# A change to a kernel

A Trainium2 kernel in Tile. Each change is traced through the code before it is run; then its result is given, and at the end why.

## The inputs

From the reference program:

~~~python
D_MODEL = 1024
BATCH = 1
SEQ = 512
DEPTH = 2
D_FF = 2816
N_SUB = 3
W_A = D_MODEL // 2
W_B = D_MODEL // 2
H_A = 8
DH_A = W_A // H_A
G_B = 8
DG_B = W_B // G_B
CONV_A = 4
CONV_B = 31
LRU_C = 8.0
W_C = D_MODEL
H_C = 8
DH_C = W_C // H_C
CHUNK = 128
EPS = 1e-6
kernel_name = "hybrid_rglru_conformer_gmlp_block"
_first_inputs = setup_inputs
_narrow_inputs = setup_inputs
~~~

The reference program's inputs, by name, type and shape:

~~~text
x: float32 [1, 512, 1024]
c: float32 [1, 1024]
ada_w: float32 [2, 1024, 9216]
ada_b: float32 [2, 9216]
norm_pre: float32 [2, 3, 1024]
norm_post: float32 [2, 3, 1024]
ffn_w13: float32 [2, 2, 1024, 5632]
ffn_w2: float32 [2, 2, 2816, 1024]
ab_w_in: float32 [1, 1024, 2048]
a_conv_w: float32 [1, 4, 512]
a_conv_b: float32 [1, 512]
a_gate_w: float32 [1, 8, 64, 128]
a_gate_b: float32 [1, 8, 128]
a_lam: float32 [1, 512]
b_conv_w: float32 [1, 31, 512]
b_conv_b: float32 [1, 512]
b_norm_g: float32 [1, 512]
b_norm_b: float32 [1, 512]
ab_w_out: float32 [1, 1024, 1024]
c_w_in: float32 [1, 1024, 2048]
c_b_in: float32 [1, 2048]
c_norm_g: float32 [1, 1024]
c_norm_b: float32 [1, 1024]
c_w_s: float32 [1, 8, 128, 128]
c_b_s: float32 [1, 8, 128]
c_w_out: float32 [1, 1024, 1024]
~~~

## The kernel

This version passes the check below.

~~~python
from contextlib import ExitStack
import concourse.bass as bass
import concourse.tile as tile
from concourse import mybir
from concourse._compat import with_exitstack
F32 = mybir.dt.float32
F32R = mybir.dt.float32r
I32 = mybir.dt.int32
AF = mybir.ActivationFunctionType
ALU = mybir.AluOpType
ADD, SUB, MUL, MAX, MIN = ALU.add, ALU.subtract, ALU.mult, ALU.max, ALU.min
P = 128
D = 1024
T = 512
KT = D // P
DFF = 2816
CHUNKS = ((0, 7), (7, 14), (14, 22))
NPAIR = 22
EPS = 1e-6
NTAIL = 6
HALVES = ((0, 256), (256, 512))
_VEC = [
    ("ada_b", 144), ("pre", 48), ("post", 48), ("acw", 16), ("acb", 4), ("lam", 4), ("gbr", 4), ("gbi", 4),
    ("bcw", 124), ("bcb", 4), ("bng", 4), ("bnb", 4), ("cbu", 8), ("cng", 8), ("cnb", 8),
]
_OFF = {}
_n = 0
for _name, _w in _VEC:
    _OFF[_name] = (_n, _w)
    _n += _w
NVEC = _n
@with_exitstack
def trunk_kernel(ctx: ExitStack, tc: tile.TileContext, a: dict, out: bass.AP):
    nc = tc.nc
    V, S, PE, G = nc.vector, nc.scalar, nc.tensor, nc.gpsimd
    cst = ctx.enter_context(tc.tile_pool(name="cst", bufs=1))
    sb = ctx.enter_context(tc.tile_pool(name="sb", bufs=1))
    ps = ctx.enter_context(tc.tile_pool(name="ps", bufs=1, space=bass.MemoryType.PSUM))
    uid = [0]
    def nm(base):
        uid[0] += 1
        return f"{base}_{uid[0]}"
    def t_tmp(w=T):
        return sb.tile([P, w], F32, tag="tmp", bufs=7, name=nm("tmp"))
    def t_small(w):
        return sb.tile([P, w], F32, tag=f"small{w}", bufs=4, name=nm("sm"))
    def t_hid(dt=F32):
        return sb.tile([P, T], dt, tag="hid", bufs=17, name=nm("hid"))
    def t_y():
        return sb.tile([P, T], F32, tag="y", bufs=8, name=nm("y"))
    def t_raw():
        return sb.tile([P, 1024], F32, tag="raw", bufs=4, name=nm("raw"))
    def t_mm(shape=(P, T)):
        return ps.tile(list(shape), F32, tag="mm", bufs=6, name=nm("mm"))
    def t_st():
        return ps.tile([P, T], F32, tag="st", bufs=2, name=nm("st"))
    cb = cst.tile([P, D], F32, name="cb")
    nc.sync.dma_start(cb, a["c"].partition_broadcast(P))
    vec = cst.tile([P, NVEC], F32, name="vec")
    nc.sync.dma_start(vec, a["vec"])
    def vc(name, i=0, w=None):
        o, n = _OFF[name]
        return vec[:, o + i : o + i + (n - i if w is None else w)]
    ones = cst.tile([P, P], F32, name="ones")
    V.memset(ones, 1.0)
    ident = cst.tile([P, P], F32, name="ident")
    G.affine_select(
        out=ident, in_=ones, pattern=[[-1, P]], compare_op=ALU.is_equal, fill=0.0, base=0, channel_multiplier=1
    )
    th0 = t_raw()
    S.activation(th0, cb, AF.Tanh, scale=0.5)
    V.scalar_tensor_tensor(cb, th0, 1.0, cb, op0=ADD, op1=MUL)
    V.tensor_scalar(cb, cb, 0.5, None, op0=MUL)
    modc = cst.tile([P, 144], F32, name="modc")
    drv = cst.tile([P, 144], F32, name="drv")
    def dcol(ph, typ, f, w=1):
        o = ph * 24 + typ * 8 + f
        return drv[:, o : o + w]
    def ada_block(ph, typ, f):
        i = ph * 24 + typ * 8 + f
        w = t_raw()
        nc.sync.dma_start(w, a["ada_w"][i])
        V.scalar_tensor_tensor(w, w, 1.0, cb, op0=MUL, op1=MUL, accum_out=modc[:, i : i + 1])
    def ada_fin(ph, typ, f, w):
        i = ph * 24 + typ * 8 + f
        m = modc[:, i : i + w]
        d = dcol(ph, typ, f, w)
        n = ph * 8 + f
        if typ == 0:
            V.tensor_tensor(d, m, vc("ada_b", i, w), op=ADD)
            return
        V.tensor_tensor(m, m, vc("ada_b", i, w), op=ADD)
        V.scalar_tensor_tensor(d, m, 1.0, vc("pre" if typ == 1 else "post", n, w), op0=ADD, op1=MUL)
        if typ == 2 and ph % 3 != 1:
            V.tensor_scalar(d, d, 0.5, None, op0=MUL)
    def ada_jobs(ph, typs):
        jobs = []
        for typ in typs:
            for f in range(KT):
                def job(typ=typ, f=f):
                    ada_block(ph, typ, f)
                    if f == KT - 1:
                        ada_fin(ph, typ, 0, KT)
                jobs.append(job)
        return jobs
    bg = []
    def run_bg(n=1):
        for _ in range(n):
            if bg:
                bg.pop(0)()
    def load_w(src, cols):
        raw = t_raw()
        nc.sync.dma_start(raw[:, :cols], src)
        wh = sb.tile([P, 1024], F32R, tag="wh", bufs=8, name=nm("wh"))
        wl = sb.tile([P, 1024], F32R, tag="wl", bufs=8, name=nm("wl"))
        S.activation(wh[:, :cols], raw[:, :cols], AF.Copy)
        V.tensor_tensor(wl[:, :cols], raw[:, :cols], wh[:, :cols].bitcast(F32), op=SUB)
        return wh, wl
    def split(hi, lo, src, scale=None):
        if scale is None:
            S.activation(hi, src, AF.Copy)
            V.tensor_tensor(lo, src, hi.bitcast(F32), op=SUB)
        else:
            S.activation(hi, src, AF.Copy, scale=scale)
            V.scalar_tensor_tensor(lo, src, scale, hi.bitcast(F32), op0=MUL, op1=SUB)
    def mm3(o, w, c0, hi, lo, start, stop, shared=False):
        wh, wl = w[0][:, c0 : c0 + P], w[1][:, c0 : c0 + P]
        PE.matmul(o, lhsT=wl, rhs=hi, start=start, stop=False, skip_group_check=shared)
        PE.matmul(o, lhsT=wh, rhs=hi, start=False, stop=False, skip_group_check=shared)
        PE.matmul(o, lhsT=wh, rhs=lo, start=False, stop=stop, skip_group_check=shared)
    def rsqrt(y, v):
        w = v.shape[1]
        V.tensor_single_scalar(y.bitcast(I32), v.bitcast(I32), 1, op=ALU.logical_shift_right)
        V.tensor_scalar(y.bitcast(I32), y.bitcast(I32), -1.0, float(0x5F3759DF), op0=MUL, op1=ADD)
        V.tensor_scalar(v, v, -0.5, None, op0=MUL)
        q = t_small(w)
        for _ in range(3):
            V.tensor_tensor(q, y, y, op=MUL)
            V.tensor_tensor(q, q, v, op=MUL)
            V.scalar_tensor_tensor(y, q, 1.5, y, op0=ADD, op1=MUL)
    def rms_bcast(acc, w):
        n = w // P
        st = t_st()
        for i in range(n):
            PE.matmul(st[:, i : i + 1], lhsT=acc[:, i * P : (i + 1) * P], rhs=ones[:, 0:1], start=True, stop=True)
        v = t_small(n)
        V.tensor_scalar(v, st[:, :n], 1.0 / D, EPS, op0=MUL, op1=ADD)
        y = t_small(n)
        rsqrt(y, v)
        bc = t_st()
        for i in range(n):
            PE.matmul(
                bc[:, i * P : (i + 1) * P], lhsT=y[:, i : i + 1].to_broadcast([P, P]), rhs=ident, start=True, stop=True
            )
        return bc[:, :w]
    xs = [cst.tile([P, T], F32, name=f"x{f}") for f in range(KT)]
    hh = [cst.tile([P, T], F32R, name=f"hh{f}") for f in range(KT)]
    hl = [cst.tile([P, T], F32R, name=f"hl{f}") for f in range(KT)]
    for f in range(KT):
        nc.sync.dma_start(xs[f], a["x"][f])
    class SumSq:
        def __init__(self, w):
            self.w = w
            self.acc = None
        def add(self, src):
            if self.acc is None:
                self.acc = sb.tile([P, self.w], F32, tag="acc", bufs=2, name=nm("acc"))
                S.activation(self.acc, src, AF.Square)
                return
            t = t_tmp(self.w)
            S.activation(t, src, AF.Square)
            V.tensor_tensor(self.acc, self.acc, t, op=ADD)
    def pre_h(ph, f, bc, lo, hi):
        t = t_tmp(hi - lo)
        V.scalar_tensor_tensor(t, xs[f][:, lo:hi], dcol(ph, 1, f), bc, op0=MUL, op1=MUL)
        S.activation(hh[f][:, lo:hi], t, AF.Identity, bias=dcol(ph, 0, f))
        V.scalar_tensor_tensor(
            hl[f][:, lo:hi], t, dcol(ph, 0, f), hh[f][:, lo:hi].bitcast(F32), op0=ADD, op1=SUB
        )
    def chain(ph, ys, ssq, lo, hi, last):
        bc = rms_bcast(ssq.acc, hi - lo)
        sq = SumSq(hi - lo)
        for f in range(KT):
            t = t_tmp(hi - lo)
            V.scalar_tensor_tensor(t, ys[f][:, lo:hi], dcol(ph, 2, f), bc, op0=MUL, op1=MUL)
            V.tensor_tensor(xs[f][:, lo:hi], xs[f][:, lo:hi], t, op=ADD)
            if last:
                nc.sync.dma_start(out[f * P : (f + 1) * P, lo:hi], xs[f][:, lo:hi])
            else:
                sq.add(xs[f][:, lo:hi])
        if last:
            return
        bc = rms_bcast(sq.acc, hi - lo)
        for f in range(KT):
            pre_h(ph + 1, f, bc, lo, hi)
    class PairHead:
        def __init__(self, src, evac):
            self.src, self.evac_pair = src, evac
            self.w = {}
            self.banks = {}
        def units(self, ks):
            for k in ks:
                self.w[k] = load_w(self.src[k], 768)
        def alloc(self, lo, hi):
            if hi - lo == T:
                prs = [(t_mm(), t_mm()) for _ in range(3)]
                self.banks[lo] = [(g[:, :], u[:, :]) for g, u in prs]
                return False
            prs = [t_mm((P, 2, 256)) for _ in range(3)]
            self.banks[lo] = [(t[:, 0, :], t[:, 1, :]) for t in prs]
            return True
        def mm_k(self, k, lo, hi, shared):
            for p in range(3):
                for s in range(2):
                    mm3(
                        self.banks[lo][p][s], self.w[k], (2 * p + s) * P, hh[k][:, lo:hi], hl[k][:, lo:hi],
                        start=(k == 0 and not (shared and s == 1)), stop=(k == KT - 1), shared=shared,
                    )
        def mm(self, lo, hi):
            shared = self.alloc(lo, hi)
            for k in range(KT):
                self.mm_k(k, lo, hi, shared)
        def evac(self, lo, hi):
            for p in range(3):
                self.evac_pair(p, *self.banks[lo][p], lo, hi)
    class FFN:
        def __init__(self, ph, n):
            self.ph = ph
            self.r, self.w2 = a[f"w13r{n}"], [a[f"w2{c}{n}"] for c in range(3)]
            self.hid = {}
            self.head = PairHead(a[f"w13h{n}"], self.evac)
        def evac(self, j, g, u, lo, hi):
            if j not in self.hid:
                self.hid[j] = (t_hid(F32R), t_hid(F32R))
            h, l = self.hid[j]
            t = t_tmp(hi - lo)
            S.activation(t, g, AF.Tanh, scale=0.5)
            V.scalar_tensor_tensor(t, t, 1.0, g, op0=ADD, op1=MUL)
            V.scalar_tensor_tensor(t, t, 0.5, u, op0=MUL, op1=MUL)
            split(h[:, lo:hi], l[:, lo:hi], t)
        def pair(self, j):
            wg = load_w(self.r[2 * (j - 3)], 1024)
            g = t_mm()
            for k in range(KT):
                mm3(g, wg, k * P, hh[k], hl[k], k == 0, k == KT - 1)
            run_bg()
            wu = load_w(self.r[2 * (j - 3) + 1], 1024)
            u = t_mm()
            for k in range(KT):
                mm3(u, wu, k * P, hh[k], hl[k], k == 0, k == KT - 1)
            self.evac(j, g, u, 0, T)
        def down(self, c, f, w, lo, hi):
            j0, j1 = CHUNKS[c]
            o = t_mm((P, hi - lo))
            for j in range(j0, j1):
                h, l = self.hid[j]
                mm3(o, w, (j - j0) * P, h[:, lo:hi], l[:, lo:hi], j == j0, j == j1 - 1)
            if c == 0:
                S.activation(self.ys[f][:, lo:hi], o, AF.Copy)
            else:
                V.tensor_tensor(self.ys[f][:, lo:hi], self.ys[f][:, lo:hi], o, op=ADD)
        def w2_unit(self, c, f):
            j0, j1 = CHUNKS[c]
            return load_w(self.w2[c][f], (j1 - j0) * P)
        def rest(self):
            self.ys = [t_y() for _ in range(KT)]
            self.ssq = [SumSq(256) for _ in range(2)]
            for c, (j0, j1) in enumerate(CHUNKS):
                for j in range(max(j0, 3), j1):
                    self.pair(j)
                for f in range(KT if c < 2 else KT - NTAIL):
                    w = self.w2_unit(c, f)
                    self.down(c, f, w, 0, T)
                    if f % 3 == 1:
                        run_bg()
                    if c == 2:
                        for i, (lo, hi) in enumerate(HALVES):
                            self.ssq[i].add(self.ys[f][:, lo:hi])
            self.wt = {f: self.w2_unit(2, f) for f in range(KT - NTAIL, KT)}
        def tail(self, i):
            lo, hi = HALVES[i]
            for f in range(KT - NTAIL, KT):
                self.down(2, f, self.wt[f], lo, hi)
                self.ssq[i].add(self.ys[f][:, lo:hi])
    class Proj:
        def rest_proj(self):
            self.ys = [None] * KT
            self.ssq = [SumSq(256) for _ in range(2)]
            for f in range(KT - NTAIL):
                w = load_w(self.wo[f], 1024)
                self.one(f, w, 0, T)
                for i, (lo, hi) in enumerate(HALVES):
                    self.ssq[i].add(self.ys[f][:, lo:hi])
            self.wt = {f: load_w(self.wo[f], 1024) for f in range(KT - NTAIL, KT)}
        def one(self, f, w, lo, hi):
            o = t_mm((P, hi - lo))
            for k in range(KT):
                mm3(o, w, k * P, self.pr[k][0][:, lo:hi], self.pr[k][1][:, lo:hi], k == 0, k == KT - 1)
            if self.ys[f] is None:
                self.ys[f] = t_y()
            S.activation(self.ys[f][:, lo:hi], o, AF.Copy)
        def tail(self, i):
            lo, hi = HALVES[i]
            for f in range(KT - NTAIL, KT):
                self.one(f, self.wt[f], lo, hi)
                self.ssq[i].add(self.ys[f][:, lo:hi])
    def feat(src, w, c0=0):
        o = t_mm()
        for k in range(KT):
            mm3(o, w, c0 + k * P, hh[k], hl[k], k == 0, k == KT - 1)
        return o
    class MixAB(Proj):
        def __init__(self, ph):
            self.ph = ph
            self.wo = a["ab_out"]
            self.v = {}
            self.pr = [None] * KT
            self.head = PairHead(a["ab_h"], self.evac)
        def evac(self, j, val, gate, lo, hi):
            if j not in self.v:
                self.v[j] = t_y()
            t = t_tmp(hi - lo)
            S.activation(t, gate, AF.Tanh, scale=0.5)
            V.scalar_tensor_tensor(self.v[j][:, lo:hi], t, 1.0, val, op0=ADD, op1=MUL)
        def consts(self):
            self.bw = cst.tile([P, 124], F32, name="bw")
            V.tensor_scalar(self.bw, vc("bcw"), 0.5, None, op0=MUL)
            self.hb = cst.tile([P, 4], F32, name="hb")
            V.tensor_scalar(self.hb, vc("bnb"), 0.5, None, op0=MUL)
            self.grp = cst.tile([P, 2], F32, name="grp")
            V.memset(self.grp, 0.0)
            V.memset(self.grp[0:64, 0:1], 1.0 / 64)
            V.memset(self.grp[64:128, 1:2], 1.0 / 64)
            blk = t_tmp(P)
            V.memset(blk, 0.0)
            V.memset(blk[0:64, 0:64], 1.0 / 64)
            V.memset(blk[64:128, 64:128], 1.0 / 64)
            self.cen = cst.tile([P, P], F32, name="cen")
            V.tensor_tensor(self.cen, ident, blk, op=SUB)
            self.decay()
        def decay(self):
            lam = vc("lam")
            k = lambda n: cst.tile([P, 4], F32, name=n)
            x, n, r, e, q, s = k("dx"), k("dn"), k("dr"), k("de"), k("dq"), k("ds")
            it = cst.tile([P, 4], I32, name="di")
            S.activation(x, lam, AF.Abs)
            V.tensor_scalar(x, x, 87.0, None, op0=MIN)
            V.tensor_scalar(n, x, 1.4426950408889634, 12582912.0, op0=MUL, op1=ADD)
            V.tensor_scalar(n, n, 12582912.0, None, op0=SUB)
            V.scalar_tensor_tensor(r, n, -0.693359375, x, op0=MUL, op1=ADD)
            V.scalar_tensor_tensor(r, n, 2.12194440e-4, r, op0=MUL, op1=ADD)
            V.tensor_scalar(r, r, -1.0, None, op0=MUL)
            coef = [1.0 / 5040, 1.0 / 720, 1.0 / 120, 1.0 / 24, 1.0 / 6, 0.5, 1.0, 1.0]
            V.tensor_scalar(e, r, coef[0], coef[1], op0=MUL, op1=ADD)
            for c in coef[2:]:
                V.tensor_tensor(e, e, r, op=MUL)
                V.tensor_scalar(e, e, c, None, op0=ADD)
            V.tensor_scalar(n, n, -1.0, 127.0, op0=MUL, op1=ADD)
            V.tensor_copy(it, n)
            V.tensor_single_scalar(it, it, 23, op=ALU.logical_shift_left)
            V.tensor_tensor(e, e, it.bitcast(F32), op=MUL)
            V.tensor_scalar(s, e, 2.0, None, op0=ADD)
            V.reciprocal(s, s)
            V.tensor_tensor(s, s, e, op=MUL)
            V.tensor_tensor(q, s, s, op=MUL)
            V.tensor_scalar(r, q, 1.0 / 17, 1.0 / 15, op0=MUL, op1=ADD)
            for c in (13, 11, 9, 7, 5, 3, 1):
                V.tensor_tensor(r, r, q, op=MUL)
                V.tensor_scalar(r, r, 1.0 / c, None, op0=ADD)
            V.tensor_tensor(r, r, s, op=MUL)
            V.tensor_scalar(n, lam, -1.0, 0.0, op0=MUL, op1=MAX)
            V.scalar_tensor_tensor(r, r, 2.0, n, op0=MUL, op1=ADD)
            self.chalf = k("dch")
            V.tensor_scalar(self.chalf, r, 4.0, None, op0=MUL)
            self.cneg = k("dcn")
            V.tensor_scalar(self.cneg, r, -8.0, None, op0=MUL)
        def conv31(self, j):
            v = self.v[j]
            o = t_hid()
            w = lambda s: self.bw[:, j * 31 + 30 - s : j * 31 + 31 - s]
            S.activation(o, v, AF.Identity, bias=vc("bcb", j, 1), scale=w(0))
            for s in range(1, 31):
                V.scalar_tensor_tensor(o[:, s:], v[:, : T - s], w(s), o[:, s:], op0=MUL, op1=ADD)
            return o
        def norm_b(self, j, o):
            c = t_mm()
            PE.matmul(c, lhsT=self.cen, rhs=o, start=True, stop=True)
            cs = t_tmp()
            S.activation(cs, c, AF.Copy)
            sq = t_tmp()
            S.activation(sq, c, AF.Square)
            st = t_st()
            for i in range(4):
                PE.matmul(
                    st[:, 2 * i : 2 * i + 2], lhsT=sq[:, i * P : (i + 1) * P], rhs=self.grp, start=True, stop=True
                )
            v8 = t_small(8)
            V.tensor_scalar(v8, st[:, :8], EPS, None, op0=ADD)
            y8 = t_small(8)
            rsqrt(y8, v8)
            ex = t_tmp()
            V.tensor_copy(
                ex.rearrange("p (i c) -> p i c", c=64), y8.unsqueeze(2).to_broadcast([P, 8, 64])
            )
            bc = t_st()
            for i in range(4):
                PE.matmul(
                    bc[:, i * P : (i + 1) * P], lhsT=ex[:, i * P : (i + 1) * P], rhs=ident, start=True, stop=True
                )
            n = t_tmp()
            V.scalar_tensor_tensor(n, cs, vc("bng", j, 1), bc, op0=MUL, op1=MUL)
            t = t_tmp()
            S.activation(t, n, AF.Tanh, bias=self.hb[:, j : j + 1], scale=0.5)
            S.activation(n, n, AF.Identity, bias=vc("bnb", j, 1))
            V.scalar_tensor_tensor(n, t, 1.0, n, op0=ADD, op1=MUL)
            h, l = t_hid(F32R), t_hid(F32R)
            split(h, l, n, scale=0.5)
            self.pr[4 + j] = (h, l)
        def conv4(self, j, o):
            x = t_y()
            w = lambda s: vc("acw", j * 4 + 3 - s, 1)
            V.tensor_scalar(x, o, w(0), vc("acb", j, 1), op0=MUL, op1=ADD)
            for s in range(1, 4):
                V.scalar_tensor_tensor(x[:, s:], o[:, : T - s], w(s), x[:, s:], op0=MUL, op1=ADD)
            return x
        def gates(self, j, x):
            gr, gi = t_mm(), t_mm()
            PE.matmul(gr, lhsT=self.gw[0][:, j * P : (j + 1) * P], rhs=x, start=True, stop=True)
            PE.matmul(gi, lhsT=self.gw[1][:, j * P : (j + 1) * P], rhs=x, start=True, stop=True)
            r, i = t_tmp(), t_tmp()
            S.activation(r, gr, AF.Sigmoid, bias=vc("gbr", j, 1))
            S.activation(i, gi, AF.Sigmoid, bias=vc("gbi", j, 1))
            V.tensor_tensor(x, i, x, op=MUL)
            return r
        def recur(self, j, x, r, ga):
            t = t_tmp()
            S.activation(t, r, AF.Tanh, scale=self.chalf[:, j : j + 1])
            S.activation(r, r, AF.Exp, scale=self.cneg[:, j : j + 1])
            V.scalar_tensor_tensor(t, r, 1.0, t, op0=ADD, op1=MUL)
            V.tensor_scalar(r, t, -1.0, 1.0, op0=MUL, op1=ADD)
            V.scalar_tensor_tensor(t, t, 2.0, t, op0=SUB, op1=MUL)
            V.tensor_scalar(t, t, -1.0, 1e-30, op0=MUL, op1=MAX)
            S.activation(t, t, AF.Sqrt)
            V.tensor_tensor(t, t, x, op=MUL)
            V.tensor_tensor_scan(x, r, t, 0.0, op0=MUL, op1=ADD)
            V.tensor_tensor(x, x, ga, op=MUL)
            h, l = t_hid(F32R), t_hid(F32R)
            split(h, l, x)
            self.pr[j] = (h, l)
        def rest(self):
            self.gw = [t_hid(), t_hid()]
            for i in range(2):
                nc.sync.dma_start(self.gw[i], a["gate_w"][:, i * T : (i + 1) * T])
            wv = load_w(a["ab_r"][0], 1024)
            val = feat(None, wv)
            wg = load_w(a["ab_r"][1], 1024)
            gate = feat(None, wg)
            self.evac(3, val, gate, 0, T)
            x, r, ga = {}, {}, {}
            acc = {}
            for j in range(4):
                o = feat(None, load_w(a["ab_r"][2 + j], 1024))
                x[j] = self.conv4(j, o)
                r[j] = self.gates(j, x[j])
            for j in range(4):
                o = feat(None, load_w(a["ab_r"][6 + j], 1024))
                ga[j] = t_hid()
                S.activation(ga[j], o, AF.Gelu_apprx_tanh)
                self.recur(j, x[j], r[j], ga[j])
            for j in range(4):
                acc[j] = self.conv31(j)
                self.norm_b(j, acc[j])
            self.rest_proj()
    class MixC(Proj):
        def __init__(self, ph):
            self.ph = ph
            self.wo = a["c_out"]
            self.head = self
            self.w = {}
            self.banks = {}
            self.v = {}
            self.pr = [None] * KT
        def units(self, ks):
            for k in ks:
                self.w[k] = load_w(a["c_v"][k], 1024)
        def mm(self, lo, hi):
            toks = range(lo // P, hi // P)
            for fh in range(2):
                for t in toks:
                    self.banks[t, fh] = None
            order = [(fh, toks) for fh in range(2)]
            groups = [[(t, fh) for t in toks for fh in range(2)]] if lo == 0 else [
                [(t, fh) for t in toks] for fh in range(2)]
            for grp in groups:
                for g in grp:
                    self.banks[g] = t_mm()
                for k in range(KT):
                    wh, wl = self.w[k]
                    for t, fh in grp:
                        o = self.banks[t, fh]
                        h, l = hh[k][:, t * P : (t + 1) * P], hl[k][:, t * P : (t + 1) * P]
                        c = slice(fh * T, (fh + 1) * T)
                        PE.matmul(o, lhsT=h, rhs=wl[:, c], start=(k == 0), stop=False)
                        PE.matmul(o, lhsT=h, rhs=wh[:, c], start=False, stop=False)
                        PE.matmul(o, lhsT=l, rhs=wh[:, c], start=False, stop=(k == KT - 1))
        def consts(self):
            self.bias = t_raw()
            nc.sync.dma_start(self.bias, a["c_bv"].partition_broadcast(P))
            bs = t_raw()
            nc.sync.dma_start(bs, a["c_bs"].partition_broadcast(P))
            self.ws = [t_hid(), t_hid()]
            self.e = [t_hid(), t_hid()]
            for i in range(2):
                raw = t_tmp()
                nc.sync.dma_start(raw, a["c_ws"][:, i * T : (i + 1) * T])
                G.affine_select(
                    out=self.ws[i], in_=raw, pattern=[[0, 4], [1, P]], compare_op=ALU.is_ge, fill=0.0, base=0,
                    channel_multiplier=-1,
                )
                rs = t_st()
                PE.matmul(rs, lhsT=ones, rhs=self.ws[i], start=True, stop=True)
                for h in range(4):
                    c = slice(h * P, (h + 1) * P)
                    V.scalar_tensor_tensor(
                        self.e[i][:, c], rs[:, c], vc("cnb", 4 * i + h, 1), bs[:, i * T + h * P : i * T + (h + 1) * P],
                        op0=MUL, op1=ADD,
                    )
        def evac(self, lo, hi):
            for t in range(lo // P, hi // P):
                stats = t_small(12)
                for fh in range(2):
                    self.v[t, fh] = t_hid()
                    v = self.v[t, fh]
                    V.tensor_tensor(v, self.banks[t, fh], self.bias[:, fh * T : (fh + 1) * T], op=ADD)
                    S.activation(v, v, AF.Gelu_apprx_tanh)
                    V.bn_stats(stats[:, 6 * fh : 6 * fh + 6], v)
                mv = t_small(2)
                V.bn_aggr(mv, stats)
                ve = t_small(1)
                V.tensor_scalar(ve, mv[:, 1:2], EPS, None, op0=ADD)
                y = t_small(1)
                rsqrt(y, ve)
                for fh in range(2):
                    v = self.v[t, fh]
                    V.tensor_scalar(v, v, mv[:, 0:1], y, op0=SUB, op1=MUL)
        def mixed(self, j, u):
            o = t_mm()
            i, c = j // 4, (j % 4) * P
            for t in range(4):
                PE.matmul(
                    o[:, t * P : (t + 1) * P], lhsT=self.v[t, i][:, c : c + P], rhs=self.ws[i][:, c : c + P],
                    start=True, stop=True,
                )
            m = t_tmp()
            V.scalar_tensor_tensor(
                m.rearrange("p (i c) -> p i c", c=P), o.rearrange("p (i c) -> p i c", c=P), vc("cng", j, 1),
                self.e[i][:, c : c + P].unsqueeze(1).to_broadcast([P, 4, P]), op0=MUL, op1=ADD,
            )
            V.tensor_tensor(m, m, u, op=MUL)
            h, l = t_hid(F32R), t_hid(F32R)
            split(h, l, m)
            self.pr[j] = (h, l)
        def rest(self):
            u = {}
            for j in range(KT):
                o = feat(None, load_w(a["c_u"][j], 1024))
                u[j] = t_y()
                S.activation(u[j], o, AF.Gelu_apprx_tanh, bias=vc("cbu", j, 1))
                if j >= 1:
                    self.mixed(j - 1, u[j - 1])
            self.mixed(KT - 1, u[KT - 1])
            self.rest_proj()
    phases = [FFN(0, 0), MixAB(1), FFN(2, 1), FFN(3, 2), MixC(4), FFN(5, 3)]
    ssq = SumSq(T)
    for f in range(KT):
        ssq.add(xs[f])
    bc = rms_bcast(ssq.acc, T)
    bcs = t_tmp()
    S.activation(bcs, bc, AF.Copy)
    ph = phases[0]
    ph.head.alloc(0, T)
    for f in range(KT):
        ada_block(0, 1, f)
        ada_fin(0, 1, f, 1)
        ada_block(0, 0, f)
        ada_fin(0, 0, f, 1)
        ph.head.units([f])
        pre_h(0, f, bcs, 0, T)
        ph.head.mm_k(f, 0, T, False)
    ph.head.evac(0, T)
    bg.extend(ada_jobs(0, (2,)))
    for n, ph in enumerate(phases):
        last = n == len(phases) - 1
        if not last:
            bg.extend(ada_jobs(n + 1, (1, 0, 2)))
        ph.rest()
        run_bg(100)
        if not last:
            nxt = phases[n + 1]
            if hasattr(nxt, "consts"):
                nxt.consts()
            nxt.head.units(range(2))
        ph.tail(0)
        chain(n, ph.ys, ph.ssq[0], 0, 256, last)
        ph.tail(1)
        if last:
            chain(n, ph.ys, ph.ssq[1], 256, 512, last)
            break
        nxt.head.units(range(2, KT))
        nxt.head.mm(0, 256)
        chain(n, ph.ys, ph.ssq[1], 256, 512, last)
        nxt.head.evac(0, 256)
        nxt.head.mm(256, 512)
        nxt.head.evac(256, 512)
def _lay_out(i):
    import numpy as np
    i = {k: np.asarray(v) for k, v in i.items()}
    col = lambda v: np.ascontiguousarray(v).reshape(-1, P).T
    o = {}
    o["x"] = i["x"][0].T.reshape(KT, P, T)
    o["c"] = i["c"]
    o["ada_w"] = i["ada_w"].transpose(0, 2, 1).reshape(144, P, D)
    gb = i["a_gate_b"][0]
    taps = lambda w: w[0].reshape(w.shape[1], 4, P).transpose(2, 1, 0).reshape(P, -1)
    o["vec"] = np.concatenate(
        [
            col(i["ada_b"]), col(i["norm_pre"]), col(i["norm_post"]), taps(i["a_conv_w"]), col(i["a_conv_b"]),
            col(i["a_lam"]), col(gb[:, :64]), col(gb[:, 64:]), taps(i["b_conv_w"]), col(i["b_conv_b"]),
            col(i["b_norm_g"]), col(i["b_norm_b"]), col(i["c_b_in"][0, :D]), col(i["c_norm_g"]), col(i["c_norm_b"]),
        ],
        axis=1,
    )
    def kmajor(w, tiles):
        k = w.reshape(w.shape[0] // P, P, w.shape[1] // P, P)
        return k[:, :, tiles].reshape(k.shape[0], P, len(tiles) * P)
    def mmajor(w, tiles):
        k = w.reshape(w.shape[0] // P, P, w.shape[1] // P, P)
        return k[:, :, tiles].transpose(2, 1, 0, 3).reshape(len(tiles), P, k.shape[0] * P)
    for n in range(4):
        w13, w2 = i["ffn_w13"][n // 2, n % 2], i["ffn_w2"][n // 2, n % 2]
        o[f"w13h{n}"] = kmajor(w13, [0, 22, 1, 23, 2, 24])
        o[f"w13r{n}"] = mmajor(w13, [t for j in range(3, NPAIR) for t in (j, j + NPAIR)])
        for c, (j0, j1) in enumerate(CHUNKS):
            o[f"w2{c}{n}"] = mmajor(w2[j0 * P : j1 * P], list(range(KT)))
    w = i["ab_w_in"][0]
    o["ab_h"] = kmajor(w, [8, 12, 9, 13, 10, 14])
    o["ab_r"] = mmajor(w, [11, 15, 4, 5, 6, 7, 0, 1, 2, 3])
    o["ab_out"] = mmajor(i["ab_w_out"][0], list(range(KT)))
    gw = np.zeros((P, 8, P), np.float32)
    for h in range(8):
        s = slice((h % 2) * 64, (h % 2) * 64 + 64)
        gw[s, h // 2, s] = i["a_gate_w"][0, h, :, :64]
        gw[s, 4 + h // 2, s] = i["a_gate_w"][0, h, :, 64:]
    o["gate_w"] = gw.reshape(P, 1024)
    w = i["c_w_in"][0]
    o["c_v"] = kmajor(w, list(range(8, 16)))
    o["c_u"] = mmajor(w, list(range(8)))
    o["c_out"] = mmajor(i["c_w_out"][0], list(range(KT)))
    o["c_ws"] = i["c_w_s"][0].transpose(2, 0, 1).reshape(P, 1024)
    o["c_bv"] = i["c_b_in"][:, D:]
    o["c_bs"] = i["c_b_s"].reshape(1, D)
    return {k: np.ascontiguousarray(v) for k, v in o.items()}
def kernel(**inputs):
    import numpy as _np
    import concourse.bacc as _bacc
    import concourse.tile as _tile
    from concourse import mybir as _mybir
    from concourse.bass_utils import run_bass_kernel_spmd as _run
    nc = _bacc.Bacc("TRN2", target_bir_lowering=False, num_devices=1)
    arrays, args = {}, {}
    for name, v in _lay_out(inputs).items():
        arrays[f"in_{name}_dram"] = v
        args[name] = nc.dram_tensor(
            f"in_{name}_dram", v.shape, _mybir.dt.from_np(v.dtype), kind="ExternalInput"
        ).ap()
    out = nc.dram_tensor("out_0_dram", (D, T), F32, kind="ExternalOutput").ap()
    with _tile.TileContext(nc) as tc:
        trunk_kernel(tc, args, out)
    r = _run(nc, [arrays], core_ids=[0])
    return _np.ascontiguousarray(r.results[0]["out_0_dram"].T)[None]
~~~

## The check

Each version is built for the chip and then run in the instruction-level simulator with its race detector on. The run must end, and the outputs must be finite and agree with the reference within bounds. A version can fail by a data race, a semaphore race, a deadlock, NaN or inf, wrong values, a read of memory that it has not written, or a refusal by the build. The simulator fills memory that was never written with NaN and refuses most reads of bytes that still belong to an earlier tile. Tile gives a tile its slot at its first write; tiles of one tag take their slots in the order in which the code first writes them, while other ready work may be reordered; a deadlock over slots is found when the kernel is built. The race detector takes semaphore waits and drains, with what follows from them, as order. Queue order serves between TensorE's matmuls and transposes, except in the row-tile case below; on another engine it does not order a compute instruction's write after an earlier compute instruction's read, whatever the distance. It also counts as data races, when nothing orders them, two engines on one PSUM bank and 32-partition quadrant, reads included; two matmuls from different row tiles of one tiling mode into one bank and quadrant; and two Pool instructions in which different Q7 cores both read or both write the same 16 partitions, the cores being counted from each operand's start partition. A wait on an engine's compute instruction covers its earlier compute instructions. Most reads of SBUF or PSUM bytes last written under another tensor's name are refused, padding included.

## Change 1, to the kernel above

~~~diff
--- before.py
+++ after.py
@@ -18,6 +18,8 @@
 NPAIR = 22
 EPS = 1e-6
 NTAIL = 6
+AT1 = (0, 1, 5)
+AT2 = (0, 2, 6)
 HALVES = ((0, 256), (256, 512))
 _VEC = [
     ("ada_b", 144), ("pre", 48), ("post", 48), ("acw", 16), ("acb", 4), ("lam", 4), ("gbr", 4), ("gbi", 4),
@@ -33,6 +35,7 @@
 def trunk_kernel(ctx: ExitStack, tc: tile.TileContext, a: dict, out: bass.AP):
     nc = tc.nc
     V, S, PE, G = nc.vector, nc.scalar, nc.tensor, nc.gpsimd
+    ctx.enter_context(tc.manual_schedule(engines={nc.tensor.engine}))
     cst = ctx.enter_context(tc.tile_pool(name="cst", bufs=1))
     sb = ctx.enter_context(tc.tile_pool(name="sb", bufs=1))
     ps = ctx.enter_context(tc.tile_pool(name="ps", bufs=1, space=bass.MemoryType.PSUM))
@@ -138,7 +141,7 @@
             V.tensor_tensor(q, y, y, op=MUL)
             V.tensor_tensor(q, q, v, op=MUL)
             V.scalar_tensor_tensor(y, q, 1.5, y, op0=ADD, op1=MUL)
-    def rms_bcast(acc, w):
+    def rms_stat(acc, w):
         n = w // P
         st = t_st()
         for i in range(n):
@@ -147,12 +150,15 @@
         V.tensor_scalar(v, st[:, :n], 1.0 / D, EPS, op0=MUL, op1=ADD)
         y = t_small(n)
         rsqrt(y, v)
+        return y
+    def rms_bcast(y):
+        n = y.shape[1]
         bc = t_st()
         for i in range(n):
             PE.matmul(
                 bc[:, i * P : (i + 1) * P], lhsT=y[:, i : i + 1].to_broadcast([P, P]), rhs=ident, start=True, stop=True
             )
-        return bc[:, :w]
+        return bc[:, : n * P]
     xs = [cst.tile([P, T], F32, name=f"x{f}") for f in range(KT)]
     hh = [cst.tile([P, T], F32R, name=f"hh{f}") for f in range(KT)]
     hl = [cst.tile([P, T], F32R, name=f"hl{f}") for f in range(KT)]
@@ -178,7 +184,9 @@
             hl[f][:, lo:hi], t, dcol(ph, 0, f), hh[f][:, lo:hi].bitcast(F32), op0=ADD, op1=SUB
         )
     def chain(ph, ys, ssq, lo, hi, last):
-        bc = rms_bcast(ssq.acc, hi - lo)
+        y = rms_stat(ssq.acc, hi - lo)
+        yield
+        bc = rms_bcast(y)
         sq = SumSq(hi - lo)
         for f in range(KT):
             t = t_tmp(hi - lo)
@@ -190,9 +198,19 @@
                 sq.add(xs[f][:, lo:hi])
         if last:
             return
-        bc = rms_bcast(sq.acc, hi - lo)
+        yield
+        y = rms_stat(sq.acc, hi - lo)
+        yield
+        bc = rms_bcast(y)
         for f in range(KT):
             pre_h(ph + 1, f, bc, lo, hi)
+    def weave(steps, gen, at):
+        for n, step in enumerate(steps):
+            step()
+            for _ in range(at.count(n)):
+                next(gen, None)
+        for _ in gen:
+            pass
     class PairHead:
         def __init__(self, src, evac):
             self.src, self.evac_pair = src, evac
@@ -218,8 +236,7 @@
                     )
         def mm(self, lo, hi):
             shared = self.alloc(lo, hi)
-            for k in range(KT):
-                self.mm_k(k, lo, hi, shared)
+            return [lambda k=k: self.mm_k(k, lo, hi, shared) for k in range(KT)]
         def evac(self, lo, hi):
             for p in range(3):
                 self.evac_pair(p, *self.banks[lo][p], lo, hi)
@@ -279,9 +296,10 @@
             self.wt = {f: self.w2_unit(2, f) for f in range(KT - NTAIL, KT)}
         def tail(self, i):
             lo, hi = HALVES[i]
-            for f in range(KT - NTAIL, KT):
+            def step(f):
                 self.down(2, f, self.wt[f], lo, hi)
                 self.ssq[i].add(self.ys[f][:, lo:hi])
+            return [lambda f=f: step(f) for f in range(KT - NTAIL, KT)]
     class Proj:
         def rest_proj(self):
             self.ys = [None] * KT
@@ -301,9 +319,10 @@
             S.activation(self.ys[f][:, lo:hi], o, AF.Copy)
         def tail(self, i):
             lo, hi = HALVES[i]
-            for f in range(KT - NTAIL, KT):
+            def step(f):
                 self.one(f, self.wt[f], lo, hi)
                 self.ssq[i].add(self.ys[f][:, lo:hi])
+            return [lambda f=f: step(f) for f in range(KT - NTAIL, KT)]
     def feat(src, w, c0=0):
         o = t_mm()
         for k in range(KT):
@@ -485,24 +504,22 @@
                 self.w[k] = load_w(a["c_v"][k], 1024)
         def mm(self, lo, hi):
             toks = range(lo // P, hi // P)
-            for fh in range(2):
-                for t in toks:
-                    self.banks[t, fh] = None
-            order = [(fh, toks) for fh in range(2)]
-            groups = [[(t, fh) for t in toks for fh in range(2)]] if lo == 0 else [
-                [(t, fh) for t in toks] for fh in range(2)]
-            for grp in groups:
-                for g in grp:
-                    self.banks[g] = t_mm()
-                for k in range(KT):
-                    wh, wl = self.w[k]
-                    for t, fh in grp:
-                        o = self.banks[t, fh]
-                        h, l = hh[k][:, t * P : (t + 1) * P], hl[k][:, t * P : (t + 1) * P]
-                        c = slice(fh * T, (fh + 1) * T)
-                        PE.matmul(o, lhsT=h, rhs=wl[:, c], start=(k == 0), stop=False)
-                        PE.matmul(o, lhsT=h, rhs=wh[:, c], start=False, stop=False)
-                        PE.matmul(o, lhsT=l, rhs=wh[:, c], start=False, stop=(k == KT - 1))
+            groups = [[(t, fh) for t in toks for fh in range(2)]]
+            if lo:
+                groups = [[(t, fh) for t in toks] for fh in range(2)]
+            def step(grp, k):
+                if k == 0:
+                    for g in grp:
+                        self.banks[g] = t_mm()
+                wh, wl = self.w[k]
+                for t, fh in grp:
+                    o = self.banks[t, fh]
+                    h, l = hh[k][:, t * P : (t + 1) * P], hl[k][:, t * P : (t + 1) * P]
+                    c = slice(fh * T, (fh + 1) * T)
+                    PE.matmul(o, lhsT=h, rhs=wl[:, c], start=(k == 0), stop=False)
+                    PE.matmul(o, lhsT=h, rhs=wh[:, c], start=False, stop=False)
+                    PE.matmul(o, lhsT=l, rhs=wh[:, c], start=False, stop=(k == KT - 1))
+            return [lambda g=g, k=k: step(g, k) for g in groups for k in range(KT)]
         def consts(self):
             self.bias = t_raw()
             nc.sync.dma_start(self.bias, a["c_bv"].partition_broadcast(P))
@@ -574,7 +591,7 @@
     ssq = SumSq(T)
     for f in range(KT):
         ssq.add(xs[f])
-    bc = rms_bcast(ssq.acc, T)
+    bc = rms_bcast(rms_stat(ssq.acc, T))
     bcs = t_tmp()
     S.activation(bcs, bc, AF.Copy)
     ph = phases[0]
@@ -600,17 +617,18 @@
             if hasattr(nxt, "consts"):
                 nxt.consts()
             nxt.head.units(range(2))
-        ph.tail(0)
-        chain(n, ph.ys, ph.ssq[0], 0, 256, last)
-        ph.tail(1)
+        for step in ph.tail(0):
+            step()
+        weave(ph.tail(1), chain(n, ph.ys, ph.ssq[0], 0, 256, last), AT1)
         if last:
-            chain(n, ph.ys, ph.ssq[1], 256, 512, last)
+            for _ in chain(n, ph.ys, ph.ssq[1], 256, 512, last):
+                pass
             break
         nxt.head.units(range(2, KT))
-        nxt.head.mm(0, 256)
-        chain(n, ph.ys, ph.ssq[1], 256, 512, last)
+        weave(nxt.head.mm(0, 256), chain(n, ph.ys, ph.ssq[1], 256, 512, last), AT2)
         nxt.head.evac(0, 256)
-        nxt.head.mm(256, 512)
+        for step in nxt.head.mm(256, 512):
+            step()
         nxt.head.evac(256, 512)
 def _lay_out(i):
     import numpy as np
~~~

### Trace

1. The diff, hunk by hunk:
 - `AT1 = (0, 1, 5)` and `AT2 = (0, 2, 6)` are new step indices.
 - `tc.manual_schedule(engines={nc.tensor.engine})` covers the whole kernel and takes TensorE out of the scheduler's reordering.
 - `rms_bcast` is split into `rms_stat` (tags `st`, `small2`/`small4`) and `rms_bcast` (tag `st`).
 - `chain` becomes a generator with yields; `weave` is new.
 - `PairHead.mm`, `FFN.tail`, `Proj.tail` and `MixC.mm` return lists of closures (tag `mm`).
 - The driver weaves `tail(1)` with chain half 0 and `head.mm(0, 256)` with chain half 1. `consts()` keeps its place before `tail(0)`.

2. `rms_stat` and `rms_bcast` shapes. For w=512, n=4 and y is [P,4]; `bc[:, : n * P]` is 512 columns. For w=256, n=2 and the slice is 256 columns. Columns `st[:, :n]` are all written by the n matmuls before `V.tensor_scalar(v, st[:, :n], ...)`. The shapes agree with the old function.

3. Generator runs. Does every piece of `chain` execute? A non-last phase: after tail step 0, `rms_stat`; after step 1, `rms_bcast`, the xs update and the `sq.add` calls; after step 5, the second `rms_stat`; then `for _ in gen` runs the second `rms_bcast` and eight `pre_h`. The last phase has one yield, so the update and output DMAs run after step 1, and the later `next(gen, None)` returns None. The final half is drained by `for _ in chain(...): pass`. Nothing is dropped.

4. Closures. `lambda f=f`, `lambda k=k` and `lambda g=g, k=k` bind at creation. `PairHead.mm` calls `alloc` when the list is made, so `self.banks[lo]` exists at step 0. `MixC.mm(0, 256)` makes one group of four banks and 8 steps; `mm(256, 512)` makes two groups of two banks and 16 steps, allocating at k == 0. This matches the removed loops.

5. Data between woven pieces. Does `head.mm(0, 256)` read hh columns before they are written? `pre_h` for columns 0:256 is traced at the end of the first weave, before `mm` is called. The second chain writes only columns 256:512 of `hh` and `hl`, while the woven matmuls read 0:256. Tail step 0 finishes `ssq[1]` only in part, but chain half 0 reads `ssq[0].acc`, which `tail(0)` completed. Closed.

6. Tag `acc`, 2 slots. ssq[0] and ssq[1] hold both. `sq.acc` in chain half 0 needs ssq[0]'s slot, whose last reader is the `rms_stat` matmuls, earlier in TensorE order than the `rms_bcast` that feeds the chain. The second chain's `sq.acc` takes the slot that the first `sq` left. No cycle.

7. Tags `st` and `small2`. Per chain the order is stat, bcast, stat, bcast over two `st` slots. Each stat tile dies at a Vector read, and each bcast tile at the update or `pre_h` that follows it, needing no later matmul. `small2` has v, y, q for each stat, with 4 slots; y lives to its bcast, so v, y, q of the next stat find three. Tag `mm`: a head keeps 3 or 4 banks and a woven chain takes none. In the first weave each tail bank is evacuated within its step. These counts close.

8. The `manual_schedule` line remains. With TensorE held to the order of the code, no matmul may run before an earlier traced one. Is there an earlier traced matmul whose input can exist only after a later one? The candidates are matmuls traced before the tails: those of `consts()`. `MixAB.consts` issues none. `MixC.consts`, called at n=3, does: `PE.matmul(rs, lhsT=ones, rhs=self.ws[i], start=True, stop=True)` for i = 0, 1.

9. Where `ws` lives: `self.ws = [t_hid(), t_hid()]` and `self.e = [t_hid(), t_hid()]`, tag `hid`, `bufs=17`. What holds that tag at that moment? Phase 3 is an FFN. Each j has two hid tiles: `self.hid[j] = (t_hid(F32R), t_hid(F32R))`. `CHUNKS[2]` is (14, 22), eight values, so 16 tiles. `rest()` runs `down` of chunk 2 only for f in 0..1 (`KT - NTAIL` = 2). `tail(0)` and `tail(1)` run `down(2, f, ...)` for f = 2..7, each reading `h[:, lo:hi]` and `l[:, lo:hi]` for every j in 14..21. So all 16 stay live until the end of `tail(1)`. The chunk 0 and chunk 1 tiles are finished by then. One slot remains of 17.

10. First writes in code order at n=3:
 - i=0: `G.affine_select(out=self.ws[0], ...)` takes the 17th slot. The matmul into `rs` runs. `V.scalar_tensor_tensor(self.e[0][:, c], ...)` is the first write of e[0] and needs an 18th.
 - i=1: the select into ws[1] needs a 19th; the matmul reads ws[1].
 ws[0] cannot give its slot back either: `mixed` reads it in phase 4, through `rhs=self.ws[i][:, c : c + P]`.

11. Follow the cycle. e[0], and behind it in the tag's order ws[1], wait for a release among the 16 hid tiles. Such a release needs the last `down` matmuls of `tail(1)`. Those come after the rs matmul for i=1 in the code, since `nxt.consts()` precedes `ph.tail(0)`. The rs matmul for i=1 waits for ws[1]. Under the new line TensorE cannot pass it, so tail(0) never starts and no hid slot is released.

12. Does it depend on timing? Slots are counted by tag, whatever the dtype, since F32 and F32R hid tiles share `tag="hid"`. Could chunk 2 have fewer than 16 tiles written by then? Its `down(2, 0, ...)` matmuls precede the consts in TensorE order and read all 16, so all are written and live before the rs matmuls can go. In the version before the change, the ready tail matmuls could be placed ahead of the rs matmul, which is how 17 slots sufficed; that freedom is what the added line withdraws.

13. Weight tags for the remaining places: at the tail six `wt` pairs and two `units(range(2))` fill the 8 `wh` and 8 `wl` slots, and `units(range(2, KT))` is traced after the first weave, so the tail matmuls that free slots precede the head matmuls that need them. That place closes.

14. Forecast: the woven reads and PSUM counts hold, but the phase 3 to phase 4 hand-over has a closed circle of slots on tag `hid` under program-order TensorE. It does not hang on chance and is met while the schedule is built, before values exist. A deadlock is expected.

Verdict before the run: it deadlocks (chance of passing: 5 in 100).

### Result

The version deadlocked.

~~~text
DeadlockException: Deadlock detected!
Tile wh_1765_10921 (needed by I-10923, InstActivation from kernel.py::119) is waiting for a slot of tag 'wh' of pool 'sb' (bufs=8); all of that tag's slots are held by wh_1673_10376, wh_1676_10382, wh_1679_10388, wh_1682_10394, wh_1685_10400, wh_1688_10406, wh_1701_10438, wh_1704_10444.
Tile raw_1770_10931 (needed by I-10932, InstDMACopy from kernel.py::116) is waiting for a slot of tag 'raw' of pool 'sb' (bufs=4); all of that tag's slots are held by raw_1690_10410, raw_1691_10412, raw_1764_10919, raw_1767_10925.
Tile hid_1694_10416 (needed by I-10423, InstTensorScalarPtr from kernel.py::541) is waiting for a slot of tag 'hid' of pool 'sb' (bufs=17); all of that tag's slots are held by hid_1574_9782, hid_1575_9783, hid_1586_9855, hid_1587_9856, hid_1598_9928, hid_1599_9929, hid_1610_10001, hid_1611_10002, hid_1622_10074, hid_1623_10075, hid_1634_10147, hid_1635_10148, hid_1646_10222, hid_1647_10223, hid_1657_10292, hid_1658_10293, hid_1692_10414.
If the tiles on a line above must be live at the same time, raise bufs= for their tag or give some of them another tag.
  line 695, in kernel: with _tile.TileContext(nc) as tc:
~~~

## Trying a fix

Steps 10 and 11 found this: `hid_1694_10416`, refused at kernel.py::541, is `e[0]`; the 17 holders are chunk 2's sixteen tiles plus `hid_1692_10414`, `ws[0]`. `consts()` must therefore follow `tail(1)`, yet precede `head.evac(0, 256)`, which reads `self.bias`.

~~~diff
--- before.py
+++ after.py
@@ -615,6 +615,4 @@
         if not last:
             nxt = phases[n + 1]
-            if hasattr(nxt, "consts"):
-                nxt.consts()
             nxt.head.units(range(2))
         for step in ph.tail(0):
@@ -627,4 +625,6 @@
         nxt.head.units(range(2, KT))
         weave(nxt.head.mm(0, 256), chain(n, ph.ys, ph.ssq[1], 256, 512, last), AT2)
+        if hasattr(nxt, "consts"):
+            nxt.consts()
         nxt.head.evac(0, 256)
         for step in nxt.head.mm(256, 512):
~~~

The `rs` matmuls now follow every `down` that frees the sixteen `hid` tiles, so both selects and `e` find slots. Their two `st` tiles reuse slots released by the second chain's Vector reads. `ws`, `e` and eight `v` take 12 of 17; in `mixed`, the splits for j=2 and j=5 wait for j=3 and j=7 matmuls, which need no split. The unseen phases 4 and 5 are the remaining risk, judged modest. Chance of passing: 87 in 100.

The patched version passed the check.

The pass confirms that tracing `consts()` behind the second weave breaks the circle; the patched version was not run on a chip. It cures the fault for the check, keeping the pin and both weaves. It gives up preparing `self.ws[0]` and its `rs` product before the tails; `e` and `self.ws[1]` had no slot there with `bufs=17`, even before the change. It also moves `MixAB.consts()`, which issues no matmul. "Must" is too strong: `self.bias = t_raw()` and its DMA take no `hid` slot and could stay. Directly after the first weave is another place, not run.

## Why change 1 failed

Tiles of one tag are first written in code order, and the added `manual_schedule` line holds TensorE to code order too, so a matmul may not depend on a slot that only later matmuls release. The first rule comes from the check, the second from the change. Setup and tail together want 16 + 4 = 20 `hid` tiles against `bufs=17`; before the change, ready tail matmuls could be scheduled ahead of the `rs` matmuls.

On a chip. The build stops while the instructions are being ordered, so no program exists and nothing reaches a chip.

The trace in hindsight. The forecast was right. Steps 8 to 11 decided it, and they hold: the message lists 17 holders and a waiting `hid` tile, as step 10 counted.

Step 13 found the `wh` order closed; the message's `wh` line fits a consequence of the stalled tails, with six `wt` and two unit tiles making the eight holders. That step 12's freedom was what saved the earlier kernel follows from the code; no run isolates it. The woven PSUM and `acc` counts of steps 6 and 7 are supported by the patched version, which passed with the weaving and the pinned TensorE kept.

To carry over. When a change pins one engine to code order, look for an instruction on it that waits, itself or through the work that makes its inputs, for a slot of a tag whose present holders are released only after later instructions on that same engine. Work that the scheduler could formerly defer, such as `consts()` traced before the tails, is where to count slots.
